# A change to a kernel

A Trainium2 kernel in Tile. Each change is traced through the code before it is run; then its result is given, and at the end why.

## The inputs

From the reference program:

~~~python
D_MODEL = 1024
BATCH = 1
SEQ = 2048
DEPTH = 1
FOURIER_WIDTH = D_MODEL // 2
FOURIER_GROUPS = 4
FOURIER_GROUP_CH = FOURIER_WIDTH // FOURIER_GROUPS
SSM_WIDTH = D_MODEL // 2
SSM_GROUP_CH = 16
SSM_GROUPS = SSM_WIDTH // SSM_GROUP_CH
SSM_STATE = 64
DT_MIN = 1e-3
DT_MAX = 1e-1
N_BRANCHES = 2
IN_WIDTH = FOURIER_WIDTH + SSM_WIDTH + N_BRANCHES * D_MODEL
MOE_GROUPS = 8
EXPERTS_PER_GROUP = 8
N_EXPERTS = MOE_GROUPS * EXPERTS_PER_GROUP
MOE_TOP_K = 2
D_EXPERT = D_MODEL // 2
MOE_BLOCK = 128
RMS_EPS = 1e-6
kernel_name = "hybrid_fnet_s5_hiermoe_encoder_block"
_drawn_inputs = setup_inputs
def setup_inputs(seed: int = 0) -> dict:
    key = jax.random.key(seed)
    ks = jax.random.split(key, 24)
    f32 = jnp.float32
    def nrm(k, shape, scale):
        return jax.random.normal(k, shape, f32) * scale
    S, F, D = SSM_WIDTH, FOURIER_WIDTH, D_MODEL
    G, N, C = SSM_GROUPS, SSM_STATE, SSM_GROUP_CH
    n_idx = jnp.arange(N, dtype=f32)
    return {
        'x': nrm(ks[0], (BATCH, SEQ, D), 1.0),
        'mix_norm_g': 1.0 + nrm(ks[1], (DEPTH, D), 0.02),
        'w_in': nrm(ks[2], (DEPTH, D, IN_WIDTH), D ** -0.5),
        'w_fourier_out': nrm(ks[3], (DEPTH, F, D), F ** -0.5),
        'ssm_A_re': -0.5 + nrm(ks[4], (DEPTH, 2, G, N), 0.01),
        'ssm_A_im': math.pi * n_idx + nrm(ks[5], (DEPTH, 2, G, N), 0.01),
        'ssm_log_dt': jax.random.uniform(ks[6], (DEPTH, 2, G), f32, math.log(DT_MIN), math.log(DT_MAX)),
        'ssm_B_re': nrm(ks[7], (DEPTH, 2, G, N, C), (2 * C) ** -0.5),
        'ssm_B_im': nrm(ks[8], (DEPTH, 2, G, N, C), (2 * C) ** -0.5),
        'ssm_C_re': nrm(ks[9], (DEPTH, 2, G, C, N), N ** -0.5),
        'ssm_C_im': nrm(ks[10], (DEPTH, 2, G, C, N), N ** -0.5),
        'ssm_D': nrm(ks[11], (DEPTH, S), 1.0),
        'ssm_w_glu': nrm(ks[12], (DEPTH, S, S), S ** -0.5),
        'w_ssm_out': nrm(ks[13], (DEPTH, S, D), S ** -0.5),
        'w_out': nrm(ks[14], (DEPTH, D, D), D ** -0.5),
        'ffn_norm_g': 1.0 + nrm(ks[15], (DEPTH, D), 0.02),
        'router_group_w': nrm(ks[16], (DEPTH, D, MOE_GROUPS), D ** -0.5),
        'router_group_b': nrm(ks[17], (DEPTH, MOE_GROUPS), 0.01),
        'router_expert_w': nrm(ks[18], (DEPTH, D, N_EXPERTS), D ** -0.5),
        'router_expert_b': nrm(ks[19], (DEPTH, N_EXPERTS), 0.01),
        'expert_w_gate': nrm(ks[20], (DEPTH, N_EXPERTS, D, D_EXPERT), D ** -0.5),
        'expert_w_up': nrm(ks[21], (DEPTH, N_EXPERTS, D, D_EXPERT), D ** -0.5),
        'expert_w_down': nrm(ks[22], (DEPTH, N_EXPERTS, D_EXPERT, D), D_EXPERT ** -0.5),
        'final_norm_g': 1.0 + nrm(ks[23], (D,), 0.02),
    }
def setup_inputs(seed=0):
    import zlib
    import numpy as np
    out = dict(_drawn_inputs(seed))
    spreads = {}
    factors = {'mix_norm_g': 3.353,
     'ssm_A_re': 64.0,
     'router_group_b': 37.183,
     'router_expert_b': 21.602,
     'final_norm_g': 8.453,
     'ssm_B_re': 2.814,
     'ssm_B_im': 2.72,
     'ssm_C_re': 2.7,
     'ssm_C_im': 2.8,
     'ffn_norm_g': 4.885}
    for name, (base, spread) in spreads.items():
        noise = np.random.default_rng([zlib.crc32(name.encode()), seed]).standard_normal(out[name].shape)
        drawn = base * np.exp(spread * noise) if base else spread * noise
        out[name] = __import__('jax').numpy.asarray(drawn.astype(out[name].dtype))
    for name, factor in factors.items():
        out[name] = (out[name] * factor).astype(out[name].dtype)
    return out
~~~

## The kernel

This version passes the check below. Parts that the changes do not touch are left out, as marked.

~~~python
import math
from contextlib import ExitStack
import numpy as np
import concourse.bass as bass
import concourse.tile as tile
from concourse import mybir
from concourse.masks import make_identity
F32 = mybir.dt.float32
F32R = mybir.dt.float32r
I32 = mybir.dt.int32
AF = mybir.ActivationFunctionType
OP = mybir.AluOpType
PSUM = bass.MemoryType.PSUM
DRAM = bass.MemoryType.DRAM
P = 128
T = 2048
D = 1024
KD = 8
EPS = 1e-6
class Pair:
    def __init__(self, h, l):
        self.h, self.l = h, l
    def __getitem__(self, key):
        return Pair(self.h[key], self.l[key])
class K:
    def __init__(self, ctx, tc, ins, out, dbg=None):
        self.ctx, self.tc, self.nc = ctx, tc, tc.nc
        self.i, self.out, self.dbg = ins, out, dbg or {}
    def pair(self, pool, shape, tag, bufs=None):
        kw = {} if bufs is None else {"bufs": bufs}
        h = pool.tile(shape, F32R, name=tag + "_h", tag=tag + "_h", **kw)
        l = pool.tile(shape, F32R, name=tag + "_l", tag=tag + "_l", **kw)
        return Pair(h, l)
    def split(self, dst, src):
        nc = self.nc
        nc.scalar.copy(dst.h, src)
        nc.vector.tensor_tensor(out=dst.l, in0=src, in1=dst.h.bitcast(F32), op=OP.subtract)
    def mm3(self, out, a, b, start, stop):
        mm = self.nc.tensor.matmul
        mm(out, a.h, b.h, start=start, stop=False)
        mm(out, a.h, b.l, start=False, stop=False)
        mm(out, a.l, b.h, start=False, stop=stop)
    def rsqrt_mean(self, pool, ss, n, tag):
        nc = self.nc
        v = pool.tile([P, n], F32, name=tag + "v", tag=tag + "v")
        y = pool.tile([P, n], F32, name=tag + "y", tag=tag + "y")
        t = pool.tile([P, n], F32, name=tag + "t", tag=tag + "t")
        nc.vector.tensor_scalar(v, ss, 1.0 / D, EPS, op0=OP.mult, op1=OP.add)
        nc.gpsimd.tensor_tensor(out=y, in0=v, in1=self.mhalf[:, :n], op=OP.pow)
        nc.vector.tensor_tensor(out=t, in0=y, in1=y, op=OP.mult)
        nc.vector.tensor_tensor(out=t, in0=t, in1=v, op=OP.mult)
        nc.vector.tensor_scalar(t, t, -0.5, 1.5, op0=OP.mult, op1=OP.add)
        nc.vector.tensor_tensor(out=y, in0=y, in1=t, op=OP.mult)
        return y
    def consts(self):
        nc, tc = self.nc, self.tc
        cp = self.cp = self.ctx.enter_context(tc.tile_pool(name="const", bufs=1))
        self.ident = cp.tile([P, P], F32, name="ident")
        make_identity(nc, self.ident)
        self.mhalf = cp.tile([P, 8], F32, name="mhalf")
        nc.vector.memset(self.mhalf, -0.5)
        self.dr = self.ctx.enter_context(tc.tile_pool(name="dr", bufs=1, space=DRAM))
        self.x2 = self.dr.tile([T, D], F32, name="x2")
    def stage_a(self):
        nc, tc, i = self.nc, self.tc, self.i
        dr = self.dr
        self.hT = [dr.tile([P, KD, T], F32, name="hTh"), dr.tile([P, KD, T], F32, name="hTl")]
        self.zs = dr.tile([32, 16, 16, P], F32, name="zs")
        self.ab_cx = ExitStack()
        abp = self.ab_cx.enter_context(tc.tile_pool(name="abp", bufs=1, side="left"))
        self.A = self.pair(abp, [P, 8, 260], "A")
        self.B = self.pair(abp, [P, 8, 256], "B")
        self.Am = self.pair(abp, [1, 260], "Am")
        with ExitStack() as cx, tc.using_default_side("right"):
            wp = cx.enter_context(tc.tile_pool(name="a_w", bufs=1))
            ld = cx.enter_context(tc.tile_pool(name="a_ld", bufs=3))
            p2 = cx.enter_context(tc.tile_pool(name="a_p2", bufs=2))
            p1 = cx.enter_context(tc.tile_pool(name="a_p1", bufs=1))
            ptr = cx.enter_context(tc.tile_pool(name="a_ptr", bufs=3, space=PSUM))
            pzs = cx.enter_context(tc.tile_pool(name="a_pzs", bufs=2, space=PSUM))
            pzf = cx.enter_context(tc.tile_pool(name="a_pzf", bufs=3, space=PSUM))
            g1 = p1.tile([P, D], F32, name="g1")
            nc.sync.dma_start(g1, i["mix_norm_g"].broadcast_to([P, D]))
            def load_pair(p):
                x = ld.tile([P, 2, D], F32, name="x", tag="ld")
                nc.sync.dma_start(x, i["x"][:, 2 * p : 2 * p + 2, :])
                return x
            def front(p, x):
                ss = p2.tile([P, 2], F32, name="ss")
                junk = p2.tile([P, D], F32, name="junk", tag="tmp")
# ... lines 91 to 96 left out
                sd = [p2.tile([P, KD, P], F32, name=n, tag="tmp") for n in ("s_raw", "d_raw")]
                for kk in range(4):
                    pt = ptr.tile([P, 2, 2, P], F32, name="pt")
# ... lines 100 to 104 left out
                    fb = p2.tile([P, 2, P], F32, name="fb")
# ... lines 106 to 108 left out
                S = self.pair(p2, [P, KD, P], "S")
# ... lines 110 to 117 left out
            for c in range(2):
                raw = ld.tile([P, 4, 512], F32, name="raw", tag="ld")
                nc.scalar.dma_start(raw, i["w_s"][:, 4 * c : 4 * c + 4, :])
                self.split(ws[:, 4 * c : 4 * c + 4], raw)
            cs = p1.tile([P, P], F32, name="cs")
# ... lines 123 to 127 left out
            def fold():
                for c in range(2):
                    raw = ld.tile([P, 4, 512], F32, name="rawf", tag="ld")
                    nc.scalar.dma_start(raw, i["w_f"][:, :, 512 * c : 512 * c + 512])
                    for k in range(4):
                        pf = pzf.tile([P, 4, P], F32, name="pf", tag="pzf")
# ... lines 134 to 143 left out
            def mms(p, hp, S, Dd):
                for m2 in range(2):
                    pz = pzs.tile([P, 2, 2 * P], F32, name="pz")
# ... lines 147 to 150 left out
                    z = p2.tile([P, 2, 2, P], F32, name="z")
# ... lines 152 to 167 left out
                pa = pzf.tile([P, 260], F32, name="pa", tag="pzf")
# ... lines 169 to 171 left out
                pb = pzf.tile([P, 256], F32, name="pb", tag="pzf")
# ... lines 173 to 175 left out
                if p == 0:
                    pm = pzf.tile([P, 260], F32, name="pm", tag="pzf")
# ... lines 178 to 186 left out
    def stage_f(self):
        nc, tc, i, dr = self.nc, self.tc, self.i, self.dr
        self.yf = dr.tile([P, KD, T], F32, name="yf")
        rx = self.f_cx = ExitStack()
        zp = rx.enter_context(tc.tile_pool(name="f_z", bufs=1, side="right"))
        p2 = rx.enter_context(tc.tile_pool(name="f_p2", bufs=2, side="right"))
        ps1 = rx.enter_context(tc.tile_pool(name="f_ps1", bufs=1, space=PSUM))
        ps2 = rx.enter_context(tc.tile_pool(name="f_ps2", bufs=2, space=PSUM))
        ZH = zp.tile([P, 4, 1026], F32R, name="ZH")
        ZL = zp.tile([P, 4, 1026], F32R, name="ZL")
        Z = Pair(ZH, ZL)
        ZN = zp.tile([96, 1026], F32R, name="ZN")
        nc.gpsimd.memset(ZN.bitcast(F32), 0.0)
        W = self.pair(zp, [P, 4, D], "W")
        WN = zp.tile([96, D], F32R, name="WN")
        nc.gpsimd.memset(WN.bitcast(F32), 0.0)
        with ExitStack() as cx:
            tp = cx.enter_context(tc.tile_pool(name="f_tab", bufs=1, side="left"))
            ld = cx.enter_context(tc.tile_pool(name="f_ld", bufs=2, side="left"))
            odd_r = tp.tile([1, 258], F32, name="odd_r")
            odd = tp.tile([1, 258], F32R, name="odd")
            nc.sync.dma_start(odd_r, i["t_odd"])
            nc.scalar.copy(odd, odd_r)
            def table(trig):
                te = self.pair(tp, [P, 4, 258], "te" + trig)
                to = self.pair(tp, [P, 4, 512], "to" + trig)
                for src, dst, n in (("t_e" + trig, te, 258), ("t_o" + trig, to, 512)):
                    for h in range(2):
                        raw = ld.tile([P, 2, n], F32, name="raw_t", tag="raw")
                        nc.sync.dma_start(raw, i[src][:, 2 * h : 2 * h + 2])
                        self.split(dst[:, 2 * h : 2 * h + 2], raw)
                return te, to
            tabs = {"c": table("c"), "s": table("s")}
            def dft(src, m, trig, cols, am=None):
                te, to = tabs[trig]
                ee = ps1.tile([P, 258], F32, name="ee", tag="ee", bufs=2)
                eo = ps1.tile([P, 258], F32, name="eo", tag="eo")
                oo = ps2.tile([P, 512], F32, name="oo", tag="oo")
# ... lines 225 to 233 left out
                E = p2.tile([P, 514], F32, name="E")
                z = p2.tile([P, 1026], F32, name="z")
                es = p2.tile([P, 258], F32, name="es")
                nc.scalar.copy(es[:m], ee[:m])
                tt = nc.vector.tensor_tensor
                def pm(out, a, b, plus):
                    if plus or trig == "c":
                        tt(out=out, in0=a, in1=b, op=OP.add if plus else OP.subtract)
                    else:
                        tt(out=out, in0=b, in1=a, op=OP.subtract)
# ... lines 244 to 276 left out
            for t, op in ((0, OP.add), (1, OP.subtract)):
                for h in range(2):
                    a = ld.tile([P, D], F32, name="wfo_a", tag="raw")
                    b = ld.tile([P, D], F32, name="wfo_b", tag="raw2")
# ... lines 281 to 284 left out
            wn = ld.tile([4, D], F32, name="wn", tag="raw")
# ... lines 286 to 289 left out
        for fb in range(KD):
            fs = slice(fb * P, (fb + 1) * P)
            for h in range(2):
                hs = slice(512 * h, 512 * h + 512)
                pp = ps1.tile([P, 512], F32, name="pp", tag="ee", bufs=2)
                qq = ps2.tile([P, 512], F32, name="qq", tag="oo")
# ... lines 296 to 300 left out
                pc = p2.tile([P, 4, P], F32, name="pc", tag="E")
                nc.scalar.copy(pc, pp.rearrange("p (q c) -> p q c", q=4))
                yt = p2.tile([P, 4, 2, P], F32, name="yt", tag="z")
# ... lines 304 to 307 left out
        row = zp.tile([2, D], F32, name="row")
        for h in range(2):
            hs = slice(512 * h, 512 * h + 512)
            pr = ps1.tile([2, 512], F32, name="pr", tag="eo")
# ... lines 312 to 318 left out
    def cmul(self, eng, o, a, b, t):
        tt = eng.tensor_tensor
        tt(out=t[0], in0=a[0], in1=b[0], op=OP.mult)
        tt(out=t[1], in0=a[1], in1=b[1], op=OP.mult)
        tt(out=o[0], in0=t[0], in1=t[1], op=OP.subtract)
        tt(out=t[0], in0=a[0], in1=b[1], op=OP.mult)
        tt(out=t[1], in0=a[1], in1=b[0], op=OP.mult)
        tt(out=o[1], in0=t[0], in1=t[1], op=OP.add)
    def round_to_int(self, x):
        ts = self.nc.vector.tensor_scalar
        ts(x, x, 12582912.0, None, op0=OP.add)
        ts(x, x, 12582912.0, None, op0=OP.subtract)
    def horner(self, out, x, coef):
        nc = self.nc
        nc.vector.tensor_scalar(out, x, coef[0], coef[1], op0=OP.mult, op1=OP.add)
        for c in coef[2:]:
            nc.vector.tensor_tensor(out=out, in0=out, in1=x, op=OP.mult)
            nc.vector.tensor_scalar(out, out, c, None, op0=OP.add)
    def exp(self, pool, x, n, tag):
        nc = self.nc
        k, r, o = (pool.tile([P, n], F32, name=tag + q) for q in "kro")
        e = pool.tile([P, n], I32, name=tag + "e")
# ... lines 341 to 351 left out
    def cos_sin(self, pool, th, n, co, si):
        nc = self.nc
        k, r, r2, q, c, s, t = (pool.tile([P, n], F32, name="cs_" + v) for v in ("k", "r", "r2", "q", "c", "s", "t"))
# ... lines 355 to 380 left out
    def ssm_setup(self, sp):
        nc, tc, i = self.nc, self.tc, self.i
        G = 32
        new = lambda n, shape: sp.tile([P] + shape, F32, name=n)
# ... lines 385 to 392 left out
        with ExitStack() as cx:
            tp = cx.enter_context(tc.tile_pool(name="s_tmp", bufs=1, side="right"))
            V = nc.vector
            tt, ts = V.tensor_tensor, V.tensor_scalar
            t = lambda n, shape=[G]: tp.tile([P] + shape, F32, name=n)
# ... lines 398 to 452 left out
            for lvl in range(2):
                R = self.rot[lvl]
# ... lines 455 to 468 left out
    def stage_s(self):
        nc, tc, i, dr = self.nc, self.tc, self.i, self.dr
        V, GP, A = nc.vector, nc.gpsimd, nc.scalar
        G, CG = 32, 4
        self.yg = dr.tile([32, 16, 16, P], F32, name="yg")
        cx = self.s_cx = ExitStack()
        rp = lambda n, b: cx.enter_context(tc.tile_pool(name=n, bufs=b, side="right"))
        sp = rp("s_sp", 1)
        self.ssm_setup(sp)
        p1, p2, p3 = rp("s_p1", 1), rp("s_p2", 2), rp("s_p3", 3)
        pss = cx.enter_context(tc.tile_pool(name="s_pss", bufs=2, space=PSUM))
        psy = cx.enter_context(tc.tile_pool(name="s_psy", bufs=1, space=PSUM))
        psk = cx.enter_context(tc.tile_pool(name="s_psk", bufs=1, space=PSUM))
        fl, bl = slice(0, 64), slice(64, 128)
        nbb = p1.tile([P, G, 16], F32, name="nbb")
        V.tensor_scalar(nbb, self.bb[1], -1.0, None, op0=OP.mult)
        dd = p1.tile([16, G, 16], F32, name="dd")
        nc.sync.dma_start(dd, i["s_d"].broadcast_to([16, 512]).rearrange("p (g o) -> p g o", o=16))
        V.tensor_tensor(out=dd, in0=dd, in1=self.ident[0:16, 0:16].unsqueeze(1).to_broadcast([16, G, 16]), op=OP.mult)
        hs = [p1.tile([P, 2, 2, 257], F32, name=f"hs{q}") for q in range(2)]
        bp = [[p1.tile([P, CG, 48], F32, name=f"bp{q}{r}") for r in range(2)] for q in range(2)]
# ... lines 490 to 493 left out
        def prep(ch):
            gs = slice(CG * ch, CG * ch + CG)
            t4 = [p1.tile([P, CG, 256], F32, name=f"t4{q}") for q in range(2)]
# ... lines 497 to 500 left out
            win = tuple(p1.tile([P, CG, 8, 16], F32, name=f"win{q}") for q in range(2))
            self.cmul(GP, win, per(self.pw_w, 16), bch(self.bb), tw)
            cy = tuple(p2.tile([P, CG, 8, 16], F32, name=f"cy{q}") for q in range(2))
            self.cmul(GP, cy, per(self.pw_c, 16), bch(self.cc), tw)
            tab = tuple(p2.tile([P, CG, 256], F32, name=f"tab{q}") for q in range(2))
# ... lines 506 to 508 left out
            winT = p1.tile([P, 2, CG, P], F32, name="winT")
            for q in range(2):
                pk = psk.tile([P, CG, P], F32, name="pw", tag="pk")
# ... lines 512 to 518 left out
            kx = p1.tile([48, CG, P], F32, name="kx")
            for h in range(2):
                pk = psk.tile([48, 2, 144], F32, name="pkk", tag="pk")
# ... lines 522 to 531 left out
            kd = dr.tile([16, CG, 240], F32, name=f"kd{ch}")
            nc.sync.dma_start(kd[:, :, 112:240], kx[0:16])
            nc.sync.dma_start(kd[:, :, 0:112], kx[32:48, :, 0:112])
            toep = p2.tile([P, CG, P], F32, name="toep")
# ... lines 536 to 538 left out
        def load_u(ch):
            u = p2.tile([P, CG, 2, P], F32, name="u")
            src = self.zs[CG * ch : CG * ch + CG].rearrange("g (h s) i c -> (s i) (g h) c", h=2)
            nc.sync.dma_start(u.rearrange("p g h c -> p (g h) c"), src)
            return u
        def main(ch, pr, u):
            winT, cy, tab, toep = pr
            yg = p1.tile([P, CG, 2, P], F32, name="ygt")
            y0 = p1.tile([16, CG, 2, P], F32, name="y0")
            for h in range(2):
                sx = p2.tile([P, 2, 2, 256], F32, name="sx")
                for g in range(2):
                    gg = 2 * h + g
                    ps = pss.tile([P, 2, 256], F32, name="ps")
# ... lines 553 to 557 left out
                m1 = p1.tile([P, 2, 2, 256], F32, name="m1")
                m2 = p1.tile([P, 2, 2, 256], F32, name="m2")
# ... lines 560 to 576 left out
                py = psy.tile([P, 2, 256], F32, name="py")
# ... lines 578 to 583 left out
                ga = p1.tile([P, 2, 256], F32, name="ga")
                gb = p1.tile([P, 2, 256], F32, name="gb")
# ... lines 586 to 606 left out
        for ch in range(nch):
            nx = (prep(ch + 1), load_u(ch + 1)) if ch + 1 < nch else None
            main(ch, *st)
            st = nx
    def stage_g(self):
        nc, tc, i, dr = self.nc, self.tc, self.i, self.dr
        self.mf = dr.tile([P, KD, T], F32, name="mf")
        self.gt = dr.tile([P, KD, T], F32, name="gt")
        with ExitStack() as cx:
            lp = lambda n, b: cx.enter_context(tc.tile_pool(name=n, bufs=b, side="left"))
            hp, p2 = lp("g_h", 1), lp("g_p2", 2)
            pg = cx.enter_context(tc.tile_pool(name="g_ps", bufs=2, space=PSUM))
            for half in range(2):
                cs = slice(1024 * half, 1024 * half + 1024)
                h = []
                for k in range(KD):
                    hk = self.pair(hp, [P, 1024], f"hk{k}")
                    nc.sync.dma_start(hk.h.bitcast(F32), self.hT[0][:, k, cs])
                    nc.sync.dma_start(hk.l.bitcast(F32), self.hT[1][:, k, cs])
                    h.append(hk)
                for mb in range(16):
                    w = self.pair(p2, [P, KD, P], "wg")
                    for k in range(0, KD, 4):
                        raw = p2.tile([P, 4, P], F32, name="wg_raw")
                        nc.sync.dma_start(raw, i["w_g"][mb, :, k : k + 4])
                        self.split(w[:, k : k + 4], raw)
                    for b in range(2):
                        c0 = 1024 * half + 512 * b
                        ps = pg.tile([P, 512], F32, name="pg")
                        for k in range(KD):
                            self.mm3(ps, w[:, k], h[k][:, 512 * b : 512 * b + 512], k == 0, k == KD - 1)
                        t = p2.tile([P, 512], F32, name="gt_t")
                        nc.scalar.activation(t, ps, AF.Tanh, scale=0.5)
                        if mb < 8:
                            y = p2.tile([P, 512], F32, name="gt_y", bufs=1)
                            nc.sync.dma_start(y, self.yf[:, mb, c0 : c0 + 512])
                            nc.vector.scalar_tensor_tensor(t, t, 1.0, y, op0=OP.add, op1=OP.mult)
                        dst = self.mf if mb < 8 else self.gt
                        nc.sync.dma_start(dst[:, mb % 8, c0 : c0 + 512], t)
    def stage_m(self):
        nc, tc, i, dr = self.nc, self.tc, self.i, self.dr
        V, A = nc.vector, nc.scalar
        self.route_setup()
        with ExitStack() as cx:
            lp = lambda n, b: cx.enter_context(tc.tile_pool(name=n, bufs=b, side="left"))
            wp = lp("m_w", 1)
            pm = cx.enter_context(tc.tile_pool(name="m_ps", bufs=3, space=PSUM))
            po = cx.enter_context(tc.tile_pool(name="m_po", bufs=2, space=PSUM))
            pt = self.pt = cx.enter_context(tc.tile_pool(name="m_pt", bufs=2, space=PSUM))
            def weights(name, kd, n):
                w = self.pair(wp, [P, kd, n], name)
                for k in range(0, kd, 2):
                    raw = rw_p.tile([P, 2, n], F32, name="raw_" + name, tag="raw")
                    nc.sync.dma_start(raw, i[name][:, k : k + 2])
                    self.split(w[:, k : k + 2], raw)
                return w
            rx = ExitStack()
            rw_p = rx.enter_context(tc.tile_pool(name="m_raw", bufs=3, side="left"))
            wglu = weights("w_glu", 4, 512)
            wso = weights("w_so", 4, D)
            wo = weights("w_out", 8, D)
            rw = wp.tile([P, KD, 72], F32, name="rw")
            nc.sync.dma_start(rw, i["w_r"])
            rb = wp.tile([P, 72], F32, name="rb")
            nc.sync.dma_start(rb, i["b_r"].broadcast_to([P, 72]))
            g2 = wp.tile([P, D], F32, name="g2")
            nc.sync.dma_start(g2, i["ffn_norm_g"].broadcast_to([P, D]))
            rx.close()
            p1, p2 = lp("m_p1", 1), lp("m_p2", 2)
            slot = [0, 8] + [0] * 14
            for t in range(1, 8):
                slot[2 * t] = t
                slot[17 - 2 * t] = 8 + t
            def glu(b):
                yr = p2.tile([P, 4, 256], F32, name="yr")
                for t in range(2):
                    for k in range(4):
                        nc.sync.dma_start(yr[:, k, t * P : t * P + P], self.yg[8 * k : 8 * k + 8, slot[2 * b + t]])
                yp = self.pair(p1, [P, 4, 256], "yp")
                self.split(yp, yr)
                y2 = self.pair(p1, [P, 4, 256], "y2")
                for m in range(4):
                    ps = pm.tile([P, 256], F32, name="pglu", tag="pm")
                    for k in range(4):
                        self.mm3(ps, wglu[:, k, m * P : m * P + P], yp[:, k], k == 0, k == 3)
                    t = p2.tile([P, 256], F32, name="tglu", tag="t512")
                    A.activation(t, ps, AF.Tanh, scale=0.25)
                    V.scalar_tensor_tensor(yr[:, m], t, 1.0, yr[:, m], op0=OP.add, op1=OP.mult)
                    self.split(y2[:, m], yr[:, m])
                return y2
            def merge(b, y2):
                mg = self.pair(p2, [P, KD, 256], "mg")
                bs = slice(256 * b, 256 * b + 256)
                for fb in range(KD):
                    f = p2.tile([P, 256], F32, name="mf_l")
                    nc.sync.dma_start(f, self.mf[:, fb, bs])
                    g = p2.tile([P, 256], F32, name="gt_l")
                    nc.sync.dma_start(g, self.gt[:, fb, bs])
                    ps = pm.tile([P, 256], F32, name="pso", tag="pm")
                    for k in range(4):
                        self.mm3(ps, wso[:, k, fb * P : fb * P + P], y2[:, k], k == 0, k == 3)
                    V.scalar_tensor_tensor(g, g, 1.0, ps, op0=OP.add, op1=OP.mult)
                    V.scalar_tensor_tensor(g, f, 4.0, g, op0=OP.mult, op1=OP.add)
                    self.split(mg[:, fb], g)
                return mg
            def out_tile(t, mg):
                tt = t % 2
                x = p2.tile([P, D], F32, name="x_l")
                nc.sync.dma_start(x, i["x"][:, t])
                for h in range(2):
                    ps = po.tile([P, 512], F32, name="po")
                    for k in range(KD):
                        self.mm3(ps, mg[:, k, tt * P : tt * P + P], wo[:, k, 512 * h : 512 * h + 512], k == 0, k == KD - 1)
                    hs = slice(512 * h, 512 * h + 512)
                    V.scalar_tensor_tensor(x[:, hs], ps, 0.125, x[:, hs], op0=OP.mult, op1=OP.add)
                nc.sync.dma_start(self.x2[t * P : t * P + P], x)
                hn = p2.tile([P, D], F32, name="hn")
                ss = p2.tile([P, 1], F32, name="ss2")
# ... lines 725 to 727 left out
                hT = p2.tile([P, KD, P], F32, name="hnT", bufs=1)
                for kk in range(2):
                    ptt = pt.tile([P, 4, P], F32, name="ptt", tag="pt")
# ... lines 731 to 733 left out
                pl = pt.tile([P, 72], F32, name="pl", tag="pt")
                for k in range(KD):
                    nc.tensor.matmul(pl, hT[:, k], rw[:, k], start=k == 0, stop=k == KD - 1)
                lg = p2.tile([P, 72], F32, name="lg")
# ... lines 738 to 744 left out
    def route_setup(self):
        nc, tc, i, dr = self.nc, self.tc, self.i, self.dr
        rp = self.rp = self.ctx.enter_context(tc.tile_pool(name="route", bufs=1, side="right"))
        self.tab = dr.tile([T * 64, 4], F32, name="tab")
        self.y01 = dr.tile([2 * T, D], F32, name="y01")
        self.tri = rp.tile([P, P], F32, name="tri")
        nc.sync.dma_start(self.tri, i["c_tri"])
        self.ones = rp.tile([P, P], F32, name="ones")
        nc.vector.memset(self.ones, 1.0)
        self.w8 = rp.tile([P, 8], F32, name="w8")
        nc.sync.dma_start(self.w8, i["c_w8"].broadcast_to([P, 8]))
        self.iota = rp.tile([P, 64], F32, name="iota")
        nc.sync.dma_start(self.iota, i["c_iota"].broadcast_to([P, 64]))
        idf = rp.tile([P, 16, 2, 2], F32, name="idf")
        nc.sync.dma_start(idf, i["c_ids"])
        self.ids = rp.tile([P, 16, 2, 2], I32, name="ids")
        nc.vector.tensor_copy(self.ids, idf)
        self.msum = rp.tile([P, 64], F32, name="msum")
        nc.vector.memset(self.msum, 0.0)
        with tc.tile_pool(name="route_e", bufs=1, side="right") as ep:
            emp = ep.tile([P, P, 4], F32, name="emp")
            nc.vector.memset(emp, 0.0)
            nc.vector.memset(emp[:, :, 0:2].bitcast(I32), 1 << 20)
            ev = self.tab.rearrange("(a p b) f -> a p (b f)", p=P, b=P)
            for a in range(T * 64 // P // P):
                nc.sync.dma_start(ev[a], emp.rearrange("p b f -> p (b f)"))
        self.rp2 = self.ctx.enter_context(tc.tile_pool(name="route2", bufs=2, side="right"))
    def route(self, t, lg, inv):
        nc, V = self.nc, self.nc.vector
        rp = self.rp2
        new = lambda n, *sh: rp.tile([P, *sh], F32, name="r_" + n)
        ts, tt, stt = V.tensor_scalar, V.tensor_tensor, V.scalar_tensor_tensor
        X = mybir.AxisListType.X
# ... lines 778 to 780 left out
        def first_max(out, vals, m):
            V.tensor_reduce(out=m, in_=vals, axis=X, op=OP.max)
            stt(code, vals, m, self.w8, op0=OP.is_equal, op1=OP.mult)
            V.tensor_reduce(out=cm, in_=code, axis=X, op=OP.max)
            ts(out, code, cm, None, op0=OP.is_equal)
        first_max(oh[:, 0], gl, mx[:, 0:1])
        ts(mx[:, 3:4], mx[:, 0:1], -0.5, None, op0=OP.mult)
        th, den, pg = new("th", 8), new("den", 8), new("pg", 1)
        nc.scalar.activation(th, gl, AF.Tanh, bias=mx[:, 3:4], scale=0.5)
        ts(den, th, -1.0, 1.0, op0=OP.mult, op1=OP.add)
        V.reciprocal(den, den)
        stt(th, th, 1.0, den, op0=OP.add, op1=OP.mult)
        V.tensor_reduce(out=pg, in_=th, axis=X, op=OP.add)
        V.reciprocal(pg, pg)
        sel, es = new("sel", 8, 8), new("es", 8)
        tt(out=sel, in0=el, in1=oh[:, 0].unsqueeze(2).to_broadcast([P, 8, 8]), op=OP.mult)
        V.tensor_reduce(out=es, in_=sel.rearrange("p g e -> p e g"), axis=X, op=OP.add)
        first_max(oh[:, 1], es, mx[:, 1:2])
        stt(es, oh[:, 1], -1e30, es, op0=OP.mult, op1=OP.add)
        first_max(oh[:, 2], es, mx[:, 2:3])
        d, td = new("d", 1), new("td", 1)
        tt(out=d, in0=mx[:, 1:2], in1=mx[:, 2:3], op=OP.subtract)
        nc.scalar.activation(td, d, AF.Tanh, scale=0.5)
        ts(pg, pg, 0.25, None, op0=OP.mult)
        ent = rp.tile([P, 2, 4], F32, name="r_ent")
        nc.vector.tensor_copy(ent[:, :, 0:2].bitcast(I32), self.ids[:, t])
        for k, sg in ((0, 1.0), (1, -1.0)):
            stt(d, td, sg, pg, op0=OP.mult, op1=OP.mult)
            tt(out=ent[:, k, 2:3], in0=pg, in1=d, op=OP.add)
            V.tensor_copy(ent[:, k, 3:4], inv)
        oe = new("oe", 2, 8, 8)
        for k in range(2):
            tt(out=oe[:, k], in0=oh[:, 0].unsqueeze(2).to_broadcast([P, 8, 8]), in1=oh[:, 1 + k].unsqueeze(1).to_broadcast([P, 8, 8]), op=OP.mult)
        of = oe.rearrange("p k g e -> p k (g e)")
        m = new("m", 64)
        tt(out=m, in0=of[:, 0], in1=of[:, 1], op=OP.add)
        pr = self.pt.tile([P, 64], F32, name="pr", tag="pt")
        nc.tensor.matmul(pr, self.tri, m, start=True, stop=False)
        nc.tensor.matmul(pr, self.ones, self.msum, start=False, stop=True)
        comb, sl = new("comb", 64), new("sl", 2)
        stt(comb, pr, 64.0, self.iota, op0=OP.mult, op1=OP.add)
        for k in range(2):
            tt(out=sel.rearrange("p g e -> p (g e)"), in0=of[:, k], in1=comb, op=OP.mult)
            V.tensor_reduce(out=sl[:, k : k + 1], in_=sel.rearrange("p g e -> p (g e)"), axis=X, op=OP.add)
        si = rp.tile([P, 2], I32, name="r_si")
        V.tensor_copy(si, sl)
        tt(out=self.msum, in0=self.msum, in1=m, op=OP.add)
        for k in range(2):
            nc.gpsimd.indirect_dma_start(
                out=self.tab, out_offset=bass.IndirectOffsetOnAxis(ap=si[:, k : k + 1], axis=0), in_=ent[:, k], in_offset=None)
    def stage_e(self):
        nc, tc, i = self.nc, self.tc, self.i
        V, A, GP = nc.vector, nc.scalar, nc.gpsimd
        cx = ExitStack()
        lp = lambda n, b: cx.enter_context(tc.tile_pool(name=n, bufs=b, side="left"))
        p1, p2, rawp, wp = lp("e_p1", 1), lp("e_p2", 2), lp("e_raw", 6), lp("e_w", 4)
        pt = cx.enter_context(tc.tile_pool(name="e_pt", bufs=2, space=PSUM))
        pgu = cx.enter_context(tc.tile_pool(name="e_pgu", bufs=4, space=PSUM))
        py = cx.enter_context(tc.tile_pool(name="e_py", bufs=2, space=PSUM))
        g2 = p1.tile([P, D], F32, name="g2e")
        nc.sync.dma_start(g2, i["ffn_norm_g"].broadcast_to([P, D]))
        NX = 3
        xgs = [p1.tile([P, D], F32, name=f"xg{q}") for q in range(NX)]
        for x in xgs:
            GP.memset(x, 0.0)
        pc = pt.tile([P, 64], F32, name="pc", tag="pt")
        nc.tensor.matmul(pc, self.ones, self.msum, start=True, stop=True)
        nb, cum, le, ov = (p1.tile([P, n], F32, name=q) for q, n in (("nb", 64), ("cum", 64), ("le", 64), ("ov", 4)))
        V.tensor_scalar(nb, pc, -1.0, 1.0 / 128, op0=OP.add, op1=OP.mult)
        V.tensor_scalar(nb, nb, -0.5 + 1.0 / 256, None, op0=OP.add)
        self.round_to_int(nb)
        V.tensor_scalar(nb, nb, 0.0, None, op0=OP.max)
        V.tensor_tensor_scan(cum, self.ones[:, 0:64], nb, 0.0, op0=OP.mult, op1=OP.add)
        part = p1.tile([P, 1], F32, name="part")
        nc.sync.dma_start(part, i["c_part"])
        V.tensor_scalar(le, cum, part, None, op0=OP.is_le)
        V.tensor_reduce(out=ov[:, 0:1], in_=le, axis=mybir.AxisListType.X, op=OP.add)
        V.tensor_tensor(out=le, in0=le, in1=nb, op=OP.mult)
        V.tensor_reduce(out=ov[:, 1:2], in_=le, axis=mybir.AxisListType.X, op=OP.add)
        V.scalar_tensor_tensor(ov[:, 1:2], ov[:, 1:2], -1.0, part, op0=OP.mult, op1=OP.add)
        V.tensor_scalar(ov[:, 1:2], ov[:, 1:2], 1.0, 128.0, op0=OP.add, op1=OP.mult)
        V.tensor_copy(ov[:, 2:3], cum[:, 63:64])
        V.tensor_copy(ov[:, 3:4], cum[:, 63:64])
        ovi = p1.tile([P, 4], I32, name="ovi")
        V.tensor_copy(ovi, ov)
        ovd = self.dr.tile([P, 4], I32, name="ovd")
        nc.sync.dma_start(ovd, ovi)
        row = p1.tile([1, P, 4], I32, name="ovrow")
        nc.sync.dma_start(row, ovd.unsqueeze(0))
        def slots(pool, src, n, tag):
            tb = pool.tile([P, n, 4], F32, name="tb" + tag)
            nc.sync.dma_start(tb, src)
            fl = pool.tile([P, n], F32, name="fl" + tag)
            V.tensor_copy(fl, tb[:, :, 1].bitcast(I32))
            V.tensor_scalar(fl, fl, float(T), None, op0=OP.is_lt)
            return tb, fl
        def weights(src, q):
            out = []
            for h in range(2):
                raw = rawp.tile([P, 2048], F32, name="raw")
                nc.sync.dma_start(raw, src[q, h])
                w = self.pair(wp, [P, 2048], "w")
                self.split(w, raw)
                out.append(w)
            return out
        def expert(tb, fl, e, xg, src):
            idx = lambda c: tb[:, e, c : c + 1].bitcast(I32)
            GP.indirect_dma_start(out=xg, out_offset=None, in_=self.x2, in_offset=bass.IndirectOffsetOnAxis(ap=idx(0), axis=0),
                                  bounds_check=T - 1, oob_is_err=False)
            xf = p2.tile([P, D], F32, name="xf")
            GP.tensor_scalar(xf, xg, fl[:, e : e + 1], None, op0=OP.mult)
            xn = p2.tile([P, D], F32, name="xn")
            V.scalar_tensor_tensor(xn, xg, tb[:, e, 3:4], g2, op0=OP.mult, op1=OP.mult)
            xT = self.pair(p2, [P, KD, P], "xT")
            for kk in range(2):
                ps = pt.tile([P, 4, P], F32, name="pst", tag="pt")
                for k in range(4):
                    nc.tensor.transpose(ps[:, k], xn[:, (4 * kk + k) * P : (4 * kk + k + 1) * P], self.ident)
                self.split(xT[:, 4 * kk : 4 * kk + 4], ps)
            gu = []
            for q in range(2):
                ps = pgu.tile([P, 512], F32, name="pgu")
                for h, w in enumerate(weights(src, q)):
                    for k in range(4):
                        kd = 4 * h + k
                        self.mm3(ps, xT[:, kd], w[:, 512 * k : 512 * k + 512], kd == 0, kd == KD - 1)
                gu.append(ps)
            a = p2.tile([P, 512], F32, name="a")
            A.activation(a, gu[0], AF.Tanh, scale=0.5)
            V.scalar_tensor_tensor(a, a, 1.0, gu[0], op0=OP.add, op1=OP.mult)
            V.tensor_tensor(out=a, in0=a, in1=gu[1], op=OP.mult)
            aT = self.pair(p2, [P, 4, P], "aT")
            ps = pt.tile([P, 4, P], F32, name="psa", tag="pt")
            for k in range(4):
                nc.tensor.transpose(ps[:, k], a[:, k * P : k * P + P], self.ident)
            self.split(aT, ps)
            yo = [py.tile([P, 512], F32, name="py") for h in range(2)]
            for h, w in enumerate(weights(src, 2)):
                for k in range(2):
                    kd = 2 * h + k
                    for n in range(2):
                        self.mm3(yo[n], aT[:, kd], w[:, 1024 * k + 512 * n : 1024 * k + 512 * n + 512], kd == 0, kd == 3)
            r = p2.tile([P, D], F32, name="r")
            for n in range(2):
                ns = slice(512 * n, 512 * n + 512)
                V.scalar_tensor_tensor(r[:, ns], yo[n], tb[:, e, 2:3], xf[:, ns], op0=OP.mult, op1=OP.add)
            GP.indirect_dma_start(out=self.y01, out_offset=bass.IndirectOffsetOnAxis(ap=idx(1), axis=0), in_=r, in_offset=None,
                                  bounds_check=2 * T - 1, oob_is_err=False)
        tb, fl = slots(p1, self.tab[0 : P * 64].rearrange("(s e) f -> s e f", e=64), 64, "m")
        for e in range(64):
            expert(tb, fl, e, xgs[e % NX], i["w_e"][e])
        tot = nc.values_load(row[0:1, 0, 2:3], min_val=0, max_val=32)
        tabv = self.tab.rearrange("(s e) f -> s e f", e=64)
        with tc.For_i(0, tot) as j:
            er = nc.values_load(row[0:1, bass.ds(j, 1), 0:1], min_val=0, max_val=63)
            br = nc.values_load(row[0:1, bass.ds(j, 1), 1:2], min_val=0, max_val=T - 128)
            to, fo = slots(p1, tabv[bass.ds(br, P), bass.ds(er, 1)], 1, "o")
            expert(to, fo, 0, xgs[0], i["w_e"][bass.ds(er, 1)].rearrange("o q h p n -> (o q) h p n"))
        cx.close()
    def stage_z(self):
        nc, tc, i = self.nc, self.tc, self.i
        V, A = nc.vector, nc.scalar
        with ExitStack() as cx:
            lp = lambda n, b: cx.enter_context(tc.tile_pool(name=n, bufs=b, side="left"))
            p1, p3 = lp("z_p1", 1), lp("z_p3", 3)
            g = p1.tile([P, D], F32, name="gf")
            nc.sync.dma_start(g, i["final_norm_g"].broadcast_to([P, D]))
            for t in range(16):
                y = [p3.tile([P, D], F32, name=f"y{k}") for k in range(2)]
                for k in range(2):
                    nc.sync.dma_start(y[k], self.y01[T * k + t * P : T * k + t * P + P])
                V.tensor_tensor(out=y[0], in0=y[0], in1=y[1], op=OP.add)
                ss = p3.tile([P, 1], F32, name="ssz")
                A.activation(y[1], y[0], AF.Square, accum_out=ss)
                inv = self.rsqrt_mean(p3, ss, 1, "z")
                V.scalar_tensor_tensor(y[1], y[0], inv, g, op0=OP.mult, op1=OP.mult)
                nc.scalar.dma_start(self.out[t * P : t * P + P], y[1])
def perm():
    tok = np.zeros((16, P), np.int64)
    c = np.arange(64)
    tok[0, :64], tok[0, 64:] = 16 * c, 16 * c + 8
    tok[1, :64], tok[1, 64:] = (T - 16 * c), T - 16 * c - 8
    tok[1, 0] = T // 2
    for p in range(1, 8):
        cc = np.arange(P)
        tok[2 * p], tok[2 * p + 1] = 16 * cc + p, T - 16 * cc - p
    return tok
def host_arrays(inp):
    a = {}
# ... lines 970 to 973 left out
    w = inp["w_in"][0]
    kp = lambda m: c(m.reshape(-1, P, m.shape[-1]).transpose(1, 0, 2))
    a["w_s"] = kp(w[:, 512:1024])
    a["w_f"] = kp(c(w[:, :512].T))
# ... lines 978 to 987 left out
    sc = 1.0 / 512
    ang = lambda ps, l: 2 * np.pi * (np.outer(n[list(ps)].ravel(), l) % T) / T
    tab = lambda ps, l, f: (sc * f(ang(ps, l))).reshape(4, P, len(l)).transpose(1, 0, 2)
    ec = tab((0, 4, 2, 6), le, np.cos).copy()
    ec[0, 0] = sc * (le % 2 == 0)
# ... lines 993 to 1002 left out
    pad = np.zeros((4, D), np.float32)
    us, ds = (np.concatenate([wf[:, q].reshape(252, D), pad]) for q in (kk, P - kk))
    r2 = lambda m: m.reshape(2, P, D)
    a["w_fo"] = c(np.concatenate([r2(up.reshape(256, D)), r2(dn.reshape(256, D)), r2(us), r2(ds)]).transpose(1, 0, 2))
    a["w_fn"] = c(wf[:, 64])
    lane = lambda m: c(m[0].transpose(0, 2, 1).reshape(P, 32))
    a["s_are"], a["s_aim"] = lane(inp["ssm_A_re"]), lane(inp["ssm_A_im"])
    a["s_dt"] = c(inp["ssm_log_dt"][0])
# ... lines 1011 to 1021 left out
    a["final_norm_g"] = c(inp["final_norm_g"][None])
    f = lambda m: np.ascontiguousarray(m, dtype=np.float32)
    a["c_tri"] = f(np.triu(np.ones((P, P)), 1))
    a["c_w8"] = f(np.arange(8, 0, -1)[None])
# ... lines 1026 to 1028 left out
    a["c_ids"] = f(np.stack([np.stack([ids, ids + T * k], -1) for k in range(2)], 2))
    gu = [inp["expert_w_" + q][0].reshape(64, 2, 4, P, 512).transpose(0, 1, 3, 2, 4).reshape(64, 2, P, 2048) for q in ("gate", "up")]
    dn = inp["expert_w_down"][0].reshape(64, 2, 2, P, D).transpose(0, 1, 3, 2, 4).reshape(64, 2, P, 2048)
    a["w_e"] = np.stack([*gu, dn], 1)
    return a
def build(tc, ins, out):
    with ExitStack() as ctx:
        k = K(ctx, tc, ins, out)
        k.consts()
        k.stage_a()
        k.stage_f()
        k.stage_s()
        k.stage_g()
        k.s_cx.close()
        k.stage_m()
        k.stage_e()
        k.stage_z()
def kernel(**inputs):
# ... lines 1047 to 1049 left out
    arrays = {f"in_{n}": a for n, a in host_arrays(inputs).items()}
    nc = bacc.Bacc("TRN2", target_bir_lowering=False, num_devices=1)
    ins = {n[3:]: nc.dram_tensor(n, a.shape, mybir.dt.from_np(a.dtype), kind="ExternalInput").ap() for n, a in arrays.items()}
    out = nc.dram_tensor("out_0", (T, D), F32, kind="ExternalOutput").ap()
    with tile.TileContext(nc) as tc:
        build(tc, ins, out)
    r = run_bass_kernel_spmd(nc, [arrays], core_ids=[0])
    got = np.empty((T, D), np.float32)
    got[perm().ravel()] = r.results[0]["out_0"]
    return got[None]
~~~

## The check

Each version is built for the chip and then run in the instruction-level simulator with its race detector on. The run must end, and the outputs must be finite and agree with the reference within bounds. A version can fail by a data race, a semaphore race, a deadlock, NaN or inf, wrong values, a read of memory that it has not written, or a refusal by the build. The simulator fills memory that was never written with NaN and refuses most reads of bytes that still belong to an earlier tile. Tile gives a tile its slot at its first write; tiles of one tag take their slots in the order in which the code first writes them, while other ready work may be reordered; a deadlock over slots is found when the kernel is built. The race detector takes semaphore waits and drains, with what follows from them, as order. Queue order serves between TensorE's matmuls and transposes, except in the row-tile case below; on another engine it does not order a compute instruction's write after an earlier compute instruction's read, whatever the distance. It also counts as data races, when nothing orders them, two engines on one PSUM bank and 32-partition quadrant, reads included; two matmuls from different row tiles of one tiling mode into one bank and quadrant; and two Pool instructions in which different Q7 cores both read or both write the same 16 partitions, the cores being counted from each operand's start partition. A wait on an engine's compute instruction covers its earlier compute instructions. Most reads of SBUF or PSUM bytes last written under another tensor's name are refused, padding included.

## Change 1, to the kernel above

~~~diff
--- before.py
+++ after.py
@@ -833,7 +833,7 @@
         V, A, GP = nc.vector, nc.scalar, nc.gpsimd
         cx = ExitStack()
         lp = lambda n, b: cx.enter_context(tc.tile_pool(name=n, bufs=b, side="left"))
-        p1, p2, rawp, wp = lp("e_p1", 1), lp("e_p2", 2), lp("e_raw", 6), lp("e_w", 4)
+        p1, p2, rawp, wp = lp("e_p1", 1), lp("e_p2", 2), lp("e_raw", 6), lp("e_w", 5)
         pt = cx.enter_context(tc.tile_pool(name="e_pt", bufs=2, space=PSUM))
         pgu = cx.enter_context(tc.tile_pool(name="e_pgu", bufs=4, space=PSUM))
         py = cx.enter_context(tc.tile_pool(name="e_py", bufs=2, space=PSUM))
@@ -874,68 +874,147 @@
             V.tensor_copy(fl, tb[:, :, 1].bitcast(I32))
             V.tensor_scalar(fl, fl, float(T), None, op0=OP.is_lt)
             return tb, fl
-        def weights(src, q):
-            out = []
-            for h in range(2):
-                raw = rawp.tile([P, 2048], F32, name="raw")
-                nc.sync.dma_start(raw, src[q, h])
-                w = self.pair(wp, [P, 2048], "w")
-                self.split(w, raw)
-                out.append(w)
-            return out
-        def expert(tb, fl, e, xg, src):
-            idx = lambda c: tb[:, e, c : c + 1].bitcast(I32)
-            GP.indirect_dma_start(out=xg, out_offset=None, in_=self.x2, in_offset=bass.IndirectOffsetOnAxis(ap=idx(0), axis=0),
+        def gather(tb, e, xg):
+            GP.indirect_dma_start(out=xg, out_offset=None, in_=self.x2,
+                                  in_offset=bass.IndirectOffsetOnAxis(ap=tb[:, e, 0:1].bitcast(I32), axis=0),
                                   bounds_check=T - 1, oob_is_err=False)
-            xf = p2.tile([P, D], F32, name="xf")
-            GP.tensor_scalar(xf, xg, fl[:, e : e + 1], None, op0=OP.mult)
-            xn = p2.tile([P, D], F32, name="xn")
+        def load(src):
+            raw = rawp.tile([P, 2048], F32, name="raw")
+            nc.sync.dma_start(raw, src)
+            return raw
+        def split_w(raw, pool_engine):
+            w = self.pair(wp, [P, 2048], "w")
+            A.copy(w.h, raw)
+            (GP if pool_engine else V).tensor_tensor(out=w.l, in0=raw, in1=w.h.bitcast(F32), op=OP.subtract)
+            return w
+        def norm(tb, fl, e, xg):
+            xf = p2.tile([P, D], F32, name="xf", bufs=3)
+            A.activation(xf, xg, AF.Copy, scale=fl[:, e : e + 1])
+            xn = p1.tile([P, D], F32, name="xn")
             V.scalar_tensor_tensor(xn, xg, tb[:, e, 3:4], g2, op0=OP.mult, op1=OP.mult)
+            return xf, xn
+        def t_x(xn):
             xT = self.pair(p2, [P, KD, P], "xT")
             for kk in range(2):
                 ps = pt.tile([P, 4, P], F32, name="pst", tag="pt")
                 for k in range(4):
                     nc.tensor.transpose(ps[:, k], xn[:, (4 * kk + k) * P : (4 * kk + k + 1) * P], self.ident)
                 self.split(xT[:, 4 * kk : 4 * kk + 4], ps)
-            gu = []
-            for q in range(2):
-                ps = pgu.tile([P, 512], F32, name="pgu")
-                for h, w in enumerate(weights(src, q)):
-                    for k in range(4):
-                        kd = 4 * h + k
-                        self.mm3(ps, xT[:, kd], w[:, 512 * k : 512 * k + 512], kd == 0, kd == KD - 1)
-                gu.append(ps)
+            return xT
+        def mm_gu(ps, xT, w, h):
+            for k in range(4):
+                kd = 4 * h + k
+                self.mm3(ps, xT[:, kd], w[:, 512 * k : 512 * k + 512], kd == 0, kd == KD - 1)
+        def silu(g):
             a = p2.tile([P, 512], F32, name="a")
-            A.activation(a, gu[0], AF.Tanh, scale=0.5)
-            V.scalar_tensor_tensor(a, a, 1.0, gu[0], op0=OP.add, op1=OP.mult)
-            V.tensor_tensor(out=a, in0=a, in1=gu[1], op=OP.mult)
+            A.activation(a, g, AF.Tanh, scale=0.5)
+            V.scalar_tensor_tensor(a, a, 1.0, g, op0=OP.add, op1=OP.mult)
+            return a
+        def t_a(a):
             aT = self.pair(p2, [P, 4, P], "aT")
             ps = pt.tile([P, 4, P], F32, name="psa", tag="pt")
             for k in range(4):
                 nc.tensor.transpose(ps[:, k], a[:, k * P : k * P + P], self.ident)
             self.split(aT, ps)
-            yo = [py.tile([P, 512], F32, name="py") for h in range(2)]
-            for h, w in enumerate(weights(src, 2)):
-                for k in range(2):
-                    kd = 2 * h + k
-                    for n in range(2):
-                        self.mm3(yo[n], aT[:, kd], w[:, 1024 * k + 512 * n : 1024 * k + 512 * n + 512], kd == 0, kd == 3)
+            return aT
+        def mm_d(yo, aT, w, h):
+            for k in range(2):
+                kd = 2 * h + k
+                for n in range(2):
+                    self.mm3(yo[n], aT[:, kd], w[:, 1024 * k + 512 * n : 1024 * k + 512 * n + 512], kd == 0, kd == 3)
+        def result(tb, e, yo, xf):
             r = p2.tile([P, D], F32, name="r")
             for n in range(2):
                 ns = slice(512 * n, 512 * n + 512)
                 V.scalar_tensor_tensor(r[:, ns], yo[n], tb[:, e, 2:3], xf[:, ns], op0=OP.mult, op1=OP.add)
-            GP.indirect_dma_start(out=self.y01, out_offset=bass.IndirectOffsetOnAxis(ap=idx(1), axis=0), in_=r, in_offset=None,
-                                  bounds_check=2 * T - 1, oob_is_err=False)
+            return r
+        def scatter(tb, e, r):
+            GP.indirect_dma_start(out=self.y01, out_offset=bass.IndirectOffsetOnAxis(ap=tb[:, e, 1:2].bitcast(I32), axis=0),
+                                  in_=r, in_offset=None, bounds_check=2 * T - 1, oob_is_err=False)
+        g_tile = lambda: pgu.tile([P, 512], F32, name="pgu")
+        y_tiles = lambda: [py.tile([P, 512], F32, name="py") for h in range(2)]
         tb, fl = slots(p1, self.tab[0 : P * 64].rearrange("(s e) f -> s e f", e=64), 64, "m")
-        for e in range(64):
-            expert(tb, fl, e, xgs[e % NX], i["w_e"][e])
+        E = 64
+        order = [(e, q, h) for s in range(E + 1) for e, q in ((s, 0), (s, 1), (s - 1, 2)) for h in range(2) if 0 <= e < E]
+        pos = {c: n for n, c in enumerate(order)}
+        raws, ws = {}, {}
+        LOAD, SPLIT, SPLIT_P = 6, 2, 3
+        on_pool = lambda c: c[1] > 0 and c[2] == 1
+        with tc.manual_schedule():
+            def load_to(n):
+                while len(raws) < min(n, len(order)):
+                    e, q, h = c = order[len(raws)]
+                    raws[c] = load(i["w_e"][e, q, h])
+            def advance(n):
+                load_to(n + LOAD)
+                for m, lead, p in ((n + SPLIT_P, SPLIT_P, True), (n + SPLIT, SPLIT, False)):
+                    for mm in range(m + 1):
+                        if mm < len(order) and order[mm] not in ws and on_pool(order[mm]) == p:
+                            ws[order[mm]] = split_w(raws[order[mm]], p)
+            xT, xf, aT, a, yo = {}, {}, {}, {}, {}
+            load_to(LOAD)
+            gather(tb, 0, xgs[0])
+            gather(tb, 1, xgs[1])
+            xf[0], xn = norm(tb, fl, 0, xgs[0])
+            xT[0] = t_x(xn)
+            for s in range(E + 1):
+                if s < E:
+                    n0 = pos[s, 0, 0]
+                    pg, pu = g_tile(), g_tile()
+                    advance(n0)
+                    mm_gu(pg, xT[s], ws[s, 0, 0], 0)
+                    if s > 1:
+                        scatter(tb, s - 2, r)
+                    if s + 2 < E:
+                        gather(tb, s + 2, xgs[(s + 2) % NX])
+                    advance(n0 + 1)
+                    mm_gu(pg, xT[s], ws[s, 0, 1], 1)
+                    if s + 1 < E:
+                        xf[s + 1], xn = norm(tb, fl, s + 1, xgs[(s + 1) % NX])
+                    advance(n0 + 2)
+                    mm_gu(pu, xT[s], ws[s, 1, 0], 0)
+                    a[s] = silu(pg)
+                    advance(n0 + 3)
+                    mm_gu(pu, xT[s], ws[s, 1, 1], 1)
+                    if s + 1 < E:
+                        xT[s + 1] = t_x(xn)
+                    V.tensor_tensor(out=a[s], in0=a[s], in1=pu, op=OP.mult)
+                elif s > 1:
+                    scatter(tb, s - 2, r)
+                if s > 0:
+                    n0 = pos[s - 1, 2, 0]
+                    y = y_tiles()
+                    advance(n0)
+                    mm_d(y, aT[s - 1], ws[s - 1, 2, 0], 0)
+                    advance(n0 + 1)
+                    mm_d(y, aT[s - 1], ws[s - 1, 2, 1], 1)
+                if s < E:
+                    aT[s] = t_a(a[s])
+                if s > 0:
+                    r = result(tb, s - 1, y, xf[s - 1])
+            scatter(tb, E - 1, r)
         tot = nc.values_load(row[0:1, 0, 2:3], min_val=0, max_val=32)
         tabv = self.tab.rearrange("(s e) f -> s e f", e=64)
         with tc.For_i(0, tot) as j:
             er = nc.values_load(row[0:1, bass.ds(j, 1), 0:1], min_val=0, max_val=63)
             br = nc.values_load(row[0:1, bass.ds(j, 1), 1:2], min_val=0, max_val=T - 128)
             to, fo = slots(p1, tabv[bass.ds(br, P), bass.ds(er, 1)], 1, "o")
-            expert(to, fo, 0, xgs[0], i["w_e"][bass.ds(er, 1)].rearrange("o q h p n -> (o q) h p n"))
+            src = i["w_e"][bass.ds(er, 1)].rearrange("o q h p n -> (o q) h p n")
+            wt = lambda q, h: split_w(load(src[q, h]), False)
+            gather(to, 0, xgs[0])
+            xo, xn = norm(to, fo, 0, xgs[0])
+            xT_o = t_x(xn)
+            pg, pu = g_tile(), g_tile()
+            for q, ps in enumerate((pg, pu)):
+                for h in range(2):
+                    mm_gu(ps, xT_o, wt(q, h), h)
+            a_o = silu(pg)
+            V.tensor_tensor(out=a_o, in0=a_o, in1=pu, op=OP.mult)
+            aT_o = t_a(a_o)
+            y = y_tiles()
+            for h in range(2):
+                mm_d(y, aT_o, wt(2, h), h)
+            scatter(to, 0, result(to, 0, y, xo))
         cx.close()
     def stage_z(self):
         nc, tc, i = self.nc, self.tc, self.i
~~~

### Trace

1. Hunks in order.
 - Pool line: `lp("e_w", 4)` becomes `lp("e_w", 5)`; tags `w_h` and `w_l` gain one 8 KiB slot each.
 - `weights`/`expert` become `gather`, `load`, `split_w`, `norm`, `t_x`, `mm_gu`, `silu`, `t_a`, `mm_d`, `result`, `scatter`. `xf` goes to 3 bufs and is made on ScalarE, `xn` moves to `p1` (1 buf), and some `w.l` are made on GpSimd.
 - The 64-expert loop becomes a software pipeline of 65 steps under `tc.manual_schedule()`, with `order`, `pos`, `raws`, `ws`, and `advance`.
 - The `For_i` body is rewritten with the same helpers.

2. Space, stage_e left side, in bytes per partition. w 2·5·8192 = 81920; raw 49152; xf 12288; xT 16384; a 4096; aT 8192; r 8192; g2e 4096; xg 12288; xn 4096; nb/cum/le 768; ov, part, ovi 96; ovrow 2048; tbm 1024; flm 256; tbo, flo 64. The sum is 204960. Beside these, const holds 544, and on the right route holds 2080 and route2 about 3520, so about 211100 against about 208 KiB usable. Part of `route` is left out, so a second comparison is useful. Stage_m runs beside the same const, route and route2 pools. Its left side: w_glu, w_so, w_out 114688; rw, rb, g2 6688; yp, y2 16384; yr 8192; mg 32768; t512, mf_l, gt_l 6144; x_l, hn 16384; hnT 4096; lg 576; ss2 64. That is 205984, already above 204960, and it builds. The new total fits beneath a total that is accepted.

3. PSUM: `pt` 2, `pgu` 4, `py` 2, that is 8 banks, unchanged. Each step writes one pg and one pu, both consumed in that step (`silu(pg)`, then the multiply by `pu`). The two y tiles are consumed by `result` in the same step. `pt` tiles are split at once. No tag holds more than its slots.

4. Chunk order by hand. s=0 gives positions 0..3: (0,0,0),(0,0,1),(0,1,0),(0,1,1). s=1 gives 4..7 for expert 1 and 8, 9 for (0,2,0),(0,2,1). s=64 gives only 382, 383 for (63,2,·). The main loop calls `advance(n0)`..`advance(n0 + 3)` and then the two down chunks, so n runs 0..383 consecutively.

5. Raw slots (6). At `advance(n)`, `load_to(n + LOAD)` issues loads up to n+5. Load n+5 needs one released slot, for which that of chunk n−1 or an earlier one can serve. `advance(n-1)` already split non-pool chunks to n+1 and pool chunks to n+2, so chunk n−1 has been split. The splits at `advance(n)` reach n+3 at most, which has been loaded. No missing `raws` key and no slot cycle.

6. W slots (5). Could allocating a pool chunk ahead of a non-pool one block the pipeline? `on_pool` holds for h=1 of q=1 and q=2. First trips: advance(0) writes 3, 0, 1, 2; advance(1) none; advance(2) writes 4; advance(3) writes 5; advance(4) writes 7, 6; advance(5) none; advance(6) writes 9, 8; advance(8) 10; advance(9) 11; advance(10) 13, 12. At advance(3), chunks 3 and 4 are live, while 0, 1, 2 have had their matmuls issued. Chunk 5 therefore has a free slot, though the oldest allocation, chunk 3, is still live. A strict ring would instead hand out chunk 3's slot and stall. Slots come from a free pool, by which a released slot is reusable whichever allocation it came from. After any advance the live chunks are at most n..n+3, four of five. No cycle on that allocation rule.

7. Tail of the same schedule: at n=382, `min(n, len(order))` stops the loads and `mm < len(order)` stops the splits. Every chunk n is in `ws` after `advance(n)`, since n ≤ n+2.

8. Small tags. `xn` (1 buf): `norm(s+1)` writes at step s; the former xn was read by `t_x` at step s−1, earlier in the code. `xf` (3): live at the end of step s are s−1, s, s+1; xf[s−2] was read by `result` at step s−1. `xT` (2): xT[s+1] is written after all four `mm_gu` of step s, and xT[s−1] was done a step before. `a` and `aT` (2): `t_a(a[s])` follows both `mm_d` of expert s−1. `r` (2): result(s−1) needs the slot of r(s−3), scattered at step s−1. All of these releases precede the claims in program order, so in-order issue cannot cycle.

9. xg rotation: `gather(tb, s + 2, xgs[(s + 2) % NX])` at step s writes the buffer of expert s−1, whose readers (`A.activation` and the `V` op in `norm`) ran at step s−2. For s=0: gathers 0, 1, then 2 into three separate tiles. Tile makes the gather wait on both reading engines. Rows skipped by `bounds_check` keep the memset zero or a former finite row, which never-written bytes cannot reach.

10. Pairing of scatter and result. At step s, `scatter(tb, s - 2, r)` uses r from the end of step s−1, which is result(s−2). s=2..63 scatter 0..61, the `elif` at s=64 scatters 62, and the final line scatters 63. Each expert is scattered once, with its own `tb` column.

11. Arithmetic. `mm_gu` starts at kd=0 and stops at kd=7, across `h` 0 and 1. Between those halves no other matmul writes the pg bank. `mm_d` opens yo[0] and yo[1] in separate banks. `silu` gives (tanh(g/2)+1)·g, later multiplied by u: the same product as before. `xf` is xg·fl, with fl 0 or 1, so ScalarE's copy with scale changes no value. `V.tensor_tensor(out=a[s], ...)` precedes `t_a(a[s])`.

12. Operands new to their engine. `A.activation(xf, xg, AF.Copy, scale=fl[:, e : e + 1])`: the Trainium skill's ScalarE page gives scale as an immediate or a per-partition pointer; fl is an F32 `[P,1]` slice written by VectorE through `slots`. `GP.tensor_tensor(out=w.l, in0=raw, in1=w.h.bitcast(F32))`: all operands are SBUF, no PSUM. Its float32r output from GpSimd is new in the printed lines; the Trainium skill does not say that it is refused. The operation is the same elementwise subtract.

13. Pool neighbours: the split's operands all start at partition 0 and span 128, so core k touches the same 16 partitions in each instruction. Gathers, scatters and splits touch different tiles except through tracked dependencies. ScalarE writes `w.h`, GpSimd reads it, and TensorE reads both halves; these are ordinary tile dependencies for which waits are made. Reuse of a w slot waits for the matmuls and the subtract.

14. `For_i` body: per chunk load, split, matmul; at most one w is live per step. pg and pu stay until `silu` and the multiply; y has two banks. xgs[0] was last read by norm(63), and the loop's gather is tracked against that. Shapes: `src[q, h]` is `[P, 2048]`, as before. Values equal the former body.

15. Weighing. No data race, wrong index or unwritten read appeared. The riskiest new access is the out-of-order claim of `w` slots (3 before 0, 1, 2), closed by `advance(3)` running after the matmuls of 0, 1 and 2 with slots taken from a free pool. Residual risk: a deadlock if slots rotated strictly, or a refusal of the GpSimd float32r output. The forecast is that the version passes.

Verdict before the run: it passes the check (chance of passing: 82 in 100).

### Result

The version passed the check.

## Why change 1 passed

A near version deadlocked:

~~~text
DeadlockException: Deadlock detected!
Tile xf_12009 (needed by I-12010, InstActivation from kernel.py::892) is waiting for a slot of tag 'xf' (without tag= or offset=, a tile's tag is its name) of pool 'e_p2' (bufs=2); all of that tag's slots are held by xf_11832, xf_11899.
Tile raw_12089 (needed by I-12090, InstDMACopy from kernel.py::883) is waiting for a slot of tag 'raw' (without tag= or offset=, a tile's tag is its name) of pool 'e_raw' (bufs=6); all of that tag's slots are held by raw_11924, raw_11970, raw_11995, raw_12013, raw_12038, raw_12071.
If the tiles on a line above must be live at the same time, raise bufs= for their tag or give some of them another tag.
[cut]
~~~

From that version to this one:

~~~diff
--- before.py
+++ after.py
@@ -889,5 +889,5 @@
             return w
         def norm(tb, fl, e, xg):
-            xf = p2.tile([P, D], F32, name="xf")
+            xf = p2.tile([P, D], F32, name="xf", bufs=3)
             A.activation(xf, xg, AF.Copy, scale=fl[:, e : e + 1])
             xn = p1.tile([P, D], F32, name="xn")
~~~

The easiest place to break was the lifetime of `xf`. In step s, `norm` writes `xf[s + 1]`, while `xf[s]` still waits for its `result` in step s+1 and `xf[s - 1]` is read only by `result(tb, s - 1, y, xf[s - 1])` at the end of step s. Three tiles are live at once. `xf = p2.tile([P, D], F32, name="xf", bufs=3)` gives each a slot.

With the pool's default of 2, the near version stopped in the build: `xf_12009`, needed by the activation of `norm`, waits while `xf_11832` and `xf_11899` hold both slots. Likely these are `xf[s + 1]`, `xf[s - 1]` and `xf[s]`. Under `tc.manual_schedule()` the read that would free `xf[s - 1]` stands later in the code than the write that needs its slot. The raw line is likely a consequence: `raw_12089` waits for splits that stand behind the stuck activation on ScalarE, since `A.copy(w.h, raw)` runs there too.

The rule, that a tile waits until a slot of its tag is released, comes from the message; the three lifetimes come from the code. The `w` slots, claimed out of order (3 before 0, 1, 2), also held: at most four of five are live.

The trace in hindsight. The forecast was right. Step 8 decided it, counting s−1, s and s+1 live for `xf` against 3 buffers. Step 6 says "At advance(3), chunks 3 and 4 are live, while 0, 1, 2 have had their matmuls issued"; `mm_gu(pu, xT[s], ws[s, 1, 0], 0)` for chunk 2 does precede `advance(n0 + 3)`, so it holds. Step 2's sum of 204960 recounts; its right-side figure rests partly on the left-out lines of `route` (the allocations printed there give 3136 of the 3520 bytes), while its stage_m sum of 205984 counts printed tiles alone, to which the left-out lines of `out_tile` can only add. The pass settles the doubts over slot rotation in step 6 and the GpSimd float32r output in step 12, for build and simulator; a chip run is not run.

To carry over. When a loop is software-pipelined under a manual schedule, count for each tag, at each write of a new tile, the tiles live at once in code order (the new one and those whose last read stands later), and compare that with `bufs`, above all for a tile made one step early and read one step late.
